# A change to a kernel

A Trainium2 kernel in Tile. Each change is traced through the code before it is run; then its result is given, and at the end why.

## The inputs

From the reference program:

~~~python
D_MODEL = 2048
BATCH = 1
SEQ = 256
DEPTH = 2
PLE_DIM = 256
POOL_EXPAND = 2
E_POOL = POOL_EXPAND * D_MODEL
POOL_WINDOWS = (2, 4, 8, 16)
N_POOL_GROUPS = len(POOL_WINDOWS)
G_POOL = E_POOL // N_POOL_GROUPS
N_HEADS = D_MODEL // 128
Q_RANK = 512
KV_RANK = 512
NOPE_DIM = 128
ROPE_DIM = 64
V_DIM = 128
QK_DIM = NOPE_DIM + ROPE_DIM
E_MLA = N_HEADS * V_DIM
ROPE_THETA = 10000.0
Q_BLOCK = 128
SM_SCALE = QK_DIM ** -0.5
NEG_INF = -1e30
EPS = 1e-6
N_POOL_LAYERS = (DEPTH + 1) // 2
N_MLA_LAYERS = DEPTH // 2
MLA_IN_DIM = Q_RANK + KV_RANK + ROPE_DIM + E_MLA
kernel_name = "hybrid_pool_mla_sandwich_ple"
_drawn_inputs = setup_inputs
def setup_inputs(seed: int = 0) -> dict:
    key = jax.random.key(seed)
    ks = jax.random.split(key, 24)
    f32 = jnp.float32
    def nrm(k, shape, fan_in):
        return jax.random.normal(k, shape, f32) * (fan_in ** -0.5)
    def gain(k, shape):
        return 1.0 + 0.02 * jax.random.normal(k, shape, f32)
    offs = jax.random.randint(ks[2], (BATCH, 1), 0, 1024, dtype=jnp.int32)
    positions = offs + jnp.arange(SEQ, dtype=jnp.int32)[None, :]
    return {
        "x": jax.random.normal(ks[0], (BATCH, SEQ, D_MODEL), f32),
        "p": jax.random.normal(ks[1], (DEPTH, BATCH, SEQ, PLE_DIM), f32),
        "positions": positions,
        "pre_norm": gain(ks[3], (DEPTH, D_MODEL)),
        "post_norm": gain(ks[4], (DEPTH, D_MODEL)),
        "pool_w_in": nrm(ks[5], (N_POOL_LAYERS, D_MODEL, 2 * E_POOL), D_MODEL),
        "pool_w_group": nrm(ks[6], (N_POOL_LAYERS, N_POOL_GROUPS, G_POOL, G_POOL), G_POOL),
        "pool_scale": gain(ks[7], (N_POOL_LAYERS, E_POOL)),
        "pool_w_out": nrm(ks[8], (N_POOL_LAYERS, E_POOL, D_MODEL), E_POOL),
        "mla_w_in": nrm(ks[9], (N_MLA_LAYERS, D_MODEL, MLA_IN_DIM), D_MODEL),
        "mla_q_norm": gain(ks[10], (N_MLA_LAYERS, Q_RANK)),
        "mla_w_uq": nrm(ks[11], (N_MLA_LAYERS, Q_RANK, N_HEADS * QK_DIM), Q_RANK),
        "mla_kv_norm": gain(ks[12], (N_MLA_LAYERS, KV_RANK)),
        "mla_w_ukv": nrm(ks[13], (N_MLA_LAYERS, KV_RANK, N_HEADS * (NOPE_DIM + V_DIM)), KV_RANK),
        "mla_w_out": nrm(ks[14], (N_MLA_LAYERS, E_MLA, D_MODEL), E_MLA),
        "ple_norm": gain(ks[15], (DEPTH, D_MODEL)),
        "ple_w_gate": nrm(ks[16], (DEPTH, D_MODEL, D_MODEL), D_MODEL),
        "ple_w_proj": nrm(ks[17], (DEPTH, PLE_DIM, D_MODEL), PLE_DIM),
    }
def setup_inputs(seed=0):
    import zlib
    import numpy as np
    out = dict(_drawn_inputs(seed))
    spreads = {}
    factors = {'post_norm': 2.795,
     'pool_scale': 3.28,
     'mla_q_norm': 5.408,
     'mla_kv_norm': 4.137,
     'ple_norm': 22.946}
    for name, (base, spread) in spreads.items():
        noise = np.random.default_rng([zlib.crc32(name.encode()), seed]).standard_normal(out[name].shape)
        drawn = base * np.exp(spread * noise) if base else spread * noise
        out[name] = __import__('jax').numpy.asarray(drawn.astype(out[name].dtype))
    for name, factor in factors.items():
        out[name] = (out[name] * factor).astype(out[name].dtype)
    return out
~~~

## The kernel

This version passes the check below.

~~~python
from contextlib import ExitStack
import numpy as np
import concourse.bass as bass
import concourse.tile as tile
from concourse import mybir
from concourse._compat import with_exitstack
F32 = mybir.dt.float32
F32R = mybir.dt.float32r
I32 = mybir.dt.int32
AF = mybir.ActivationFunctionType
ALU = mybir.AluOpType
AX = mybir.AxisListType
P = 128
D = 2048
T = 256
KD = D // P
E = 4096
GW = 1024
WINDOWS = (2, 4, 8, 16)
PLE = 256
H = 16
RQ = 512
RKV = 512
ROPE = 64
NOPE = 128
VD = 128
SM_SCALE = float((NOPE + ROPE) ** -0.5)
NEG = -1e30
EPS = 1e-6
THETA = 10000.0
PAD = 16
CH = 8
SLOTS = 56
N_TILES = 3248
KO_POOL = 4
KO_GATE = 5
KO_LAT = 5
KO_OUT = 5
TWO_PI = 6.283185307179586
C1 = 6.28125
C2 = 0.0019350051879882812
C3 = TWO_PI - C1 - C2
MAGIC = 12582912.0
V_PRE = (0, 80)
V_POST = (16, 96)
V_PLE = (32, 112)
V_SCALE = 48
V_Q = 128
V_KV = 132
NV = 136
K_INV = 0
K_SGN = 1
K_EDGE = (2, 3, 6, 13)
K_ID = 28
K_MASK = K_ID + P
NK = K_MASK + P
def _matrices(inp):
    mi = inp["mla_w_in"][0]
    kpe = mi[:, RQ + RKV : RQ + RKV + ROPE]
    uq = inp["mla_w_uq"][0].reshape(RQ, H, NOPE + ROPE)
    ukv = inp["mla_w_ukv"][0].reshape(RKV, H, NOPE + VD)
    w = {
        "pool_in": inp["pool_w_in"][0],
        "lat": mi[:, : RQ + RKV],
        "kpe": np.concatenate([kpe, kpe], 1),
        "mla_g": mi[:, RQ + RKV + ROPE :],
        "q_pe": uq[:, :, NOPE:].reshape(RQ, H * ROPE),
        "q_no": uq[:, :, :NOPE].reshape(RQ, H * NOPE),
        "k_no": ukv[:, :, :NOPE].reshape(RKV, H * NOPE),
        "v": ukv[:, :, NOPE:].reshape(RKV, H * VD),
        "out0": inp["pool_w_out"][0],
        "out1": inp["mla_w_out"][0],
    }
    for g in range(4):
        w[f"mix{g}"] = inp["pool_w_group"][0, g]
    for layer in range(2):
        w[f"proj{layer}"] = inp["ple_w_proj"][layer]
        w[f"gate{layer}"] = inp["ple_w_gate"][layer]
    return w
def _pack(inp, order):
    w = _matrices(inp)
    out = np.empty((N_TILES // CH, P, CH * P), np.float32)
    for i, (name, k, m) in enumerate(order):
        c, j = divmod(i, CH)
        out[c, :, j * P : (j + 1) * P] = w[name][k * P : (k + 1) * P, m * P : (m + 1) * P]
    return out
def _consts():
    c = np.zeros((P, NK), np.float32)
    inv = (THETA ** (-np.arange(0, ROPE, 2, dtype=np.float64) / ROPE)).astype(np.float32)
    c[:, K_INV] = np.tile(inv, 4)
    c[:, K_SGN] = np.tile(np.repeat(np.float32([-1.0, 1.0]), 32), 2)
    for w, at in zip(WINDOWS, K_EDGE):
        c[:, at : at + w - 1] = (w / np.arange(1, w, dtype=np.float64)).astype(np.float32)
    c[:, K_ID : K_ID + P] = np.eye(P, dtype=np.float32)
    q, k = np.arange(P)[:, None], np.arange(P)[None, :]
    c[:, K_MASK : K_MASK + P] = np.where(k <= q, 0.0, NEG).astype(np.float32)
    return c
@with_exitstack
def tile_trunk(ctx: ExitStack, tc: tile.TileContext, ws, xp, pp, pos, vec, cst, outT):
    nc = tc.nc
    n_chunks = ws.shape[0]
    one = ctx.enter_context(tc.tile_pool(name="one", bufs=1))
    wp = ctx.enter_context(tc.tile_pool(name="wp", bufs=1))
    ap = ctx.enter_context(tc.tile_pool(name="ap", bufs=1))
    psp = ctx.enter_context(tc.tile_pool(name="psp", bufs=8, space=bass.MemoryType.PSUM))
    uid = [0]
    def nm(s):
        uid[0] += 1
        return f"{s}_{uid[0]}"
    def matmul(*a, **k):
        tc.keep_in_program_order(nc.tensor.matmul(*a, **k))
    def transpose(*a):
        tc.keep_in_program_order(nc.tensor.transpose(*a))
    def act_tile(dt=F32R):
        return ap.tile([P, 2 * T], dt, tag="act", name=nm("act"), bufs=SLOTS)
    halves = {}
    def f_tile(kind):
        t = halves.pop(kind, None)
        if t is not None:
            return t[:, T:]
        t = halves[kind] = act_tile(F32)
        return t[:, :T]
    def own_tile(tag, bufs):
        return ap.tile([P, T], F32, tag=tag, name=nm(tag), bufs=bufs)
    def tmp_tile():
        return own_tile("tmp", 6)
    def ps_tile():
        return psp.tile([P, 2 * T], F32, tag="ps", name=nm("ps"))
    class Weights:
        AHEAD_LOAD = 4
        AHEAD_SPLIT = 3
        def __init__(self):
            self.order = []
            self.raw, self.hl = {}, {}
            self.loaded = self.cut_to = 0
        def load(self):
            c = self.loaded
            self.loaded += 1
            t = self.raw[c] = wp.tile([P, CH * P], F32, tag="raw", name=nm("raw"), bufs=5)
            n = 2 if c < 2 else 1
            s = CH * P // n
            for i in range(n):
                nc.sync.dma_start(t[:, i * s : (i + 1) * s], ws[c][:, i * s : (i + 1) * s])
        def cut(self):
            c = self.cut_to
            self.cut_to += 1
            t = self.raw.pop(c)
            hl = self.hl[c] = wp.tile([P, 2, CH * P], F32R, tag="hl", name=nm("hl"), bufs=6)
            n = 2 if c < 2 else 1
            s = CH * P // n
            for i in range(n):
                r = slice(i * s, (i + 1) * s)
                nc.scalar.copy(hl[:, 0, r], t[:, r])
                nc.vector.tensor_tensor(hl[:, 1, r], t[:, r], hl[:, 0, r].bitcast(F32), ALU.subtract)
        def take(self, *tiles):
            c, j = divmod(len(self.order), CH)
            n = len(tiles)
            assert j + n <= CH
            self.order += tiles
            if j == 0:
                self.hl.pop(c - 1, None)
                while self.loaded < min(n_chunks, c + self.AHEAD_LOAD + 1):
                    self.load()
                ahead = min(self.AHEAD_SPLIT, c)
                while self.cut_to < min(n_chunks, c + ahead + 1):
                    self.cut()
            r = slice(j * P, (j + n) * P)
            return self.hl[c][:, 0, r], self.hl[c][:, 1, r]
    W = Weights()
    vs = one.tile([P, NV], F32, name="vs")
    cs = one.tile([P, NK], F32, name="cs")
    ident = cs[:, K_ID : K_ID + P]
    ones = one.tile([P, P], F32, name="ones")
    nc.gpsimd.memset(ones, 1.0)
    mean_d = one.tile([P, 1], F32, name="mean_d")
    nc.gpsimd.memset(mean_d, 1.0 / D)
    mean_r = one.tile([P, 1], F32, name="mean_r")
    nc.gpsimd.memset(mean_r, 1.0 / RQ)
    def col(i):
        return vs[:, i : i + 1]
    def split(src, gain=None):
        t = act_tile()
        if gain is None:
            nc.scalar.copy(t[:, :T], src)
            nc.vector.tensor_tensor(t[:, T:], src, t[:, :T].bitcast(F32), ALU.subtract)
        else:
            nc.scalar.activation(t[:, :T], src, AF.Copy, scale=gain)
            nc.vector.scalar_tensor_tensor(
                t[:, T:], src, gain, t[:, :T].bitcast(F32), ALU.mult, ALU.subtract
            )
        return t
    def mm(ps, x, w, first, last):
        hi, lo = W.take(w)
        matmul(ps, hi, x, start=first, stop=False)
        matmul(ps[:, :T], lo, x[:, :T], start=False, stop=last)
    def linear(xs, name, m):
        ps = ps_tile()
        n = len(xs)
        for k, x in enumerate(xs):
            mm(ps, x, (name, k, m), k == 0, k == n - 1)
        return ps
    def linear_short(xs, name, m):
        ps = ps_tile()[:, :T]
        n = len(xs)
        for k, x in enumerate(xs):
            hi, lo = W.take((name, k, m))
            matmul(ps, hi, x[:, :T], start=k == 0, stop=False)
            matmul(ps, hi, x[:, T:], start=False, stop=False)
            matmul(ps, lo, x[:, :T], start=False, stop=k == n - 1)
        return ps
    def outer_step(pss, x, name, k, n):
        for m, ps in enumerate(pss):
            mm(ps, x, (name, k, m), k == 0, k == n - 1)
    def whole(ps, out):
        t = tmp_tile()
        nc.scalar.copy(t, ps[:, T:])
        nc.vector.tensor_tensor(out, ps[:, :T], t, ALU.add)
        return out
    def add_square(acc, t, first):
        if first:
            nc.scalar.activation(acc, t, AF.Square)
        else:
            s = tmp_tile()
            nc.scalar.activation(s, t, AF.Square)
            nc.vector.tensor_tensor(acc, acc, s, ALU.add)
    def small(dt=F32):
        return ap.tile([P, 2], dt, tag="small", name=nm("small"), bufs=8)
    def rstd_steps(accs, mean):
        ps = ps_tile()
        for b in range(2):
            for i, acc in enumerate(accs):
                matmul(
                    ps[:, b : b + 1], acc[:, b * P : (b + 1) * P], mean,
                    start=i == 0, stop=i == len(accs) - 1,
                )
        m = small()
        nc.vector.tensor_scalar(m, ps[:, 0:2], EPS, None, ALU.add)
        y = small(I32)
        nc.vector.tensor_scalar(y, m.bitcast(I32), -0.5, 1597463007.0, ALU.mult, ALU.add)
        y = y.bitcast(F32)
        for _ in range(3):
            t, u, z = small(), small(), small()
            nc.vector.tensor_tensor(t, y, y, ALU.mult)
            nc.vector.scalar_tensor_tensor(u, t, -0.5, m, ALU.mult, ALU.mult)
            nc.vector.scalar_tensor_tensor(z, u, 1.5, y, ALU.add, ALU.mult)
            y = z
        dg = own_tile("dg", 2)
        for b in range(2):
            nc.vector.tensor_scalar(dg[:, b * P : (b + 1) * P], ident, y[:, b : b + 1], None, ALU.mult)
        yield None
        ps = ps_tile()[:, :T]
        matmul(ps, ones, dg, start=True, stop=True)
        r = own_tile("rstd", 3)
        nc.scalar.copy(r, ps)
        yield r
    nc.sync.dma_start(vs, vec)
    x_t = []
    for j in range(KD // 2):
        t = act_tile(F32)
        x_t += [t[:, :T], t[:, T:]]
        if j == 0:
            nc.sync.dma_start(t[:, :T], xp[:, 0, :])
            W.load()
            nc.sync.dma_start(t[:, T:], xp[:, 1, :])
        else:
            nc.sync.dma_start(t, xp[:, 2 * j : 2 * j + 2, :])
        if j % 2 == 1:
            W.load()
    nc.scalar.dma_start(cs, cst)
    u_buf = [one.tile([P, PAD + T], F32, name=f"u{i}") for i in range(4)]
    for t in u_buf:
        nc.gpsimd.memset(t[:, :PAD], 0.0)
    n_u = [0]
    def pooled(ps, rs, g):
        w = WINDOWS[g]
        u = u_buf[n_u[0] % len(u_buf)]
        n_u[0] += 1
        t = whole(ps, tmp_tile())
        nc.vector.tensor_tensor(u[:, PAD:], t, rs, ALU.mult)
        s, n = u, PAD + T
        step = 1
        while step < w:
            z = ap.tile([P, PAD + T], F32, tag="win", name=nm("win"), bufs=3)
            lo = 2 * step - 1
            nc.vector.tensor_tensor(z[:, lo:], s[:, lo:], s[:, lo - step : n - step], ALU.add)
            s = z
            step *= 2
        e = K_EDGE[g]
        nc.vector.tensor_tensor(
            s[:, PAD : PAD + w - 1], s[:, PAD : PAD + w - 1], cs[:, e : e + w - 1], ALU.mult
        )
        d = tmp_tile()
        nc.vector.scalar_tensor_tensor(d, s[:, PAD:], 1.0 / w, u[:, PAD:], ALU.mult, ALU.subtract)
        return split(d)
    def silu_gate(ps, rs):
        t = whole(ps, tmp_tile())
        nc.vector.tensor_tensor(t, t, rs, ALU.mult)
        s = f_tile("sg")
        nc.scalar.activation(s, t, AF.Silu)
        return s
    xs, pss = [], [ps_tile() for _ in range(KO_POOL)]
    for k in range(KD):
        xs.append(split(x_t[k], col(V_PRE[0] + k)))
        outer_step(pss, xs[k], "pool_in", k, KD)
    acc = own_tile("acc", 2)
    for k in range(KD):
        add_square(acc, x_t[k], k == 0)
    rs = None
    gated = []
    for g in range(4):
        pl = []
        if g == 0:
            pss.append(linear(xs, "pool_in", KO_POOL))
            st = rstd_steps([acc], mean_d)
            next(st)
            pss.append(linear(xs, "pool_in", KO_POOL + 1))
            rs = next(st)
            for ps in pss:
                pl.append(pooled(ps, rs, g))
        while len(pl) < 8:
            pl.append(pooled(linear(xs, "pool_in", 8 * g + len(pl)), rs, g))
        sg = [silu_gate(linear(xs, "pool_in", 32 + 8 * g + i), rs) for i in range(8)]
        for i in range(8):
            ps = linear(pl, f"mix{g}", i)
            t = whole(ps, tmp_tile())
            nc.vector.scalar_tensor_tensor(t, t, col(V_SCALE + 8 * g + i), sg[i], ALU.mult, ALU.mult)
            gated.append(split(t))
    def load_p(layer):
        t = act_tile(F32)
        nc.sync.dma_start(t, pp[layer])
        return [split(t[:, :T]), split(t[:, T:])]
    def load_h():
        h = []
        for j in range(KD // 2):
            t = act_tile(F32)
            nc.sync.dma_start(t, xp[:, 2 * j : 2 * j + 2, :])
            h += [t[:, :T], t[:, T:]]
        return h
    pi = one.tile([P, T], I32, name="pi")
    nc.gpsimd.dma_start(pi, pos.partition_broadcast(P))
    cosT = one.tile([P, T], F32, name="cosT")
    sinT = one.tile([P, T], F32, name="sinT")
    def angles():
        a, n, nh, r = (tmp_tile() for _ in range(4))
        nc.vector.tensor_copy(a, pi)
        nc.vector.tensor_scalar(a, a, cs[:, K_INV : K_INV + 1], None, ALU.mult)
        nc.vector.tensor_scalar(n, a, 1.0 / TWO_PI, MAGIC, ALU.mult, ALU.add)
        nc.vector.tensor_scalar(n, n, -MAGIC, None, ALU.add)
        nc.vector.tensor_scalar(nh, n, MAGIC * 4096.0, None, ALU.add)
        nc.vector.tensor_scalar(nh, nh, -MAGIC * 4096.0, None, ALU.add)
        nc.vector.tensor_tensor(n, n, nh, ALU.subtract)
        for c in (C1, C2, C3):
            for q in (nh, n):
                nc.vector.scalar_tensor_tensor(a, q, -c, a, ALU.mult, ALU.add)
        pi_f = float(np.nextafter(np.float32(np.pi), np.float32(0)))
        nc.vector.tensor_scalar(a, a, pi_f, -pi_f, ALU.min, ALU.max)
        nc.scalar.activation(sinT, a, AF.Sin, scale=cs[:, K_SGN : K_SGN + 1])
        nc.vector.tensor_scalar(r, a, -1.0, None, ALU.mult)
        nc.vector.tensor_tensor(r, r, a, ALU.max)
        nc.vector.tensor_scalar(r, r, -1.0, TWO_PI / 4, ALU.mult, ALU.add)
        nc.scalar.activation(cosT, r, AF.Sin)
    def mixer_end(layer, src, h, pss):
        name = f"out{layer}"
        o, acc, sq = [], own_tile("acc", 2), None
        for m in range(KD):
            if m == 4:
                ps_ = load_p(layer)
            if m == 6 and h is None:
                h = load_h()
            if m == 8 and layer == 0:
                angles()
            t = f_tile("o")
            o.append(t)
            if m == KD - 1:
                ps = linear_short(src, name, m)
                sq = tmp_tile()
                nc.scalar.activation(sq, ps, AF.Square)
                nc.vector.tensor_copy(t, ps)
                continue
            whole(pss[m] if m < len(pss) else linear(src, name, m), t)
            add_square(acc, t, m == 0)
        proj = []
        def proj_tiles(n):
            for _ in range(n):
                t = f_tile("proj")
                nc.scalar.copy(t, linear_short(ps_, f"proj{layer}", len(proj)))
                proj.append(t)
        proj_tiles(2)
        st = rstd_steps([acc, sq], mean_d)
        next(st)
        proj_tiles(6)
        rs = next(st)
        proj_tiles(4)
        acc2 = own_tile("acc", 2)
        xs, pss = [], [ps_tile() for _ in range(KO_GATE)]
        for k in range(KD):
            t = tmp_tile()
            nc.vector.scalar_tensor_tensor(t, o[k], col(V_POST[layer] + k), rs, ALU.mult, ALU.mult)
            nc.vector.tensor_tensor(h[k], h[k], t, ALU.add)
            xs.append(split(h[k], col(V_PLE[layer] + k)))
            outer_step(pss, xs[k], f"gate{layer}", k, KD)
            if len(proj) < KD:
                proj_tiles(1)
        for k in range(KD):
            add_square(acc2, h[k], k == 0)
        st = rstd_steps([acc2], mean_d)
        acc3 = own_tile("acc", 2) if layer == 0 else None
        nxt = []
        pss.append(linear(xs, f"gate{layer}", KO_GATE))
        next(st)
        pss.append(linear(xs, f"gate{layer}", KO_GATE + 1))
        rs2 = next(st)
        for m in range(KD):
            last = m == KD - 1
            z = tmp_tile()
            if last:
                nc.vector.tensor_tensor(z, linear_short(xs, f"gate{layer}", m), rs2, ALU.mult)
            else:
                ps = pss[m] if m < len(pss) else linear(xs, f"gate{layer}", m)
                whole(ps, z)
                nc.vector.tensor_tensor(z, z, rs2, ALU.mult)
            nc.scalar.activation(z, z, AF.Sigmoid)
            nc.vector.tensor_tensor(z, proj[m], z, ALU.mult)
            nc.vector.tensor_tensor(h[m], h[m], z, ALU.add)
            if layer == 0:
                nxt.append(split(h[m], col(V_PRE[1] + m)))
                add_square(acc3, h[m], m == 0)
            else:
                nc.sync.dma_start(outT[m], h[m])
        return h, nxt, acc3
    h, xs, acc = mixer_end(0, gated, None, [])
    def rope(x, out):
        sw = tmp_tile()
        for b in range(4):
            s = b ^ 1
            nc.scalar.copy(sw[32 * b : 32 * b + 32, :], x[32 * s : 32 * s + 32, :])
        t = tmp_tile()
        nc.vector.tensor_tensor(t, x, cosT, ALU.mult)
        nc.vector.tensor_tensor(sw, sw, sinT, ALU.mult)
        nc.vector.tensor_tensor(out, t, sw, ALU.add)
        return out
    pss = [ps_tile() for _ in range(KO_LAT)]
    for k in range(KD):
        outer_step(pss, xs[k], "lat", k, KD)
    st = rstd_steps([acc], mean_d)
    pss.append(linear(xs, "lat", KO_LAT))
    next(st)
    pss.append(linear(xs, "lat", KO_LAT + 1))
    rs = next(st)
    lat, accs = [], [own_tile("acc", 2), own_tile("acc", 2)]
    def latent(m):
        ps = pss[m] if m < len(pss) else linear(xs, "lat", m)
        t = whole(ps, tmp_tile())
        z = f_tile("lat")
        nc.vector.tensor_tensor(z, t, rs, ALU.mult)
        add_square(accs[m // 4], z, m % 4 == 0)
        lat.append(z)
    for m in range(8):
        latent(m)
    def normed(i, r, gain):
        out = []
        for m in range(4):
            z = lat[4 * i + m]
            nc.vector.tensor_tensor(z, z, r, ALU.mult)
            out.append(split(z, col(gain + m)))
        return out
    t = whole(linear(xs, "kpe", 0), tmp_tile())
    kraw = f_tile("k")
    nc.vector.tensor_tensor(kraw, t, rs, ALU.mult)
    kro = f_tile("k")
    rope(kraw, kro)
    kpe = []
    for b in range(2):
        t = f_tile("kpe")
        o = P // 2 * (1 - b)
        nc.gpsimd.memset(t[o : o + P // 2, :], 0.0)
        i = P // 2 * b
        nc.scalar.copy(t[i : i + P // 2, :], kro[i : i + P // 2, :])
        kpe.append(t)
    sg = []
    def gates(n):
        for _ in range(n):
            sg.append(silu_gate(linear(xs, "mla_g", len(sg)), rs))
    gates(3)
    st = [rstd_steps([a], mean_r) for a in accs]
    next(st[0])
    next(st[1])
    gates(1)
    ql = normed(0, next(st[0]), V_Q)
    kvl = normed(1, next(st[1]), V_KV)
    gates(2)
    qr = []
    for m in range(8):
        t = whole(linear(ql, "q_pe", m), tmp_tile())
        qr.append(rope(t, f_tile("qr")))
    gates(H - len(sg))
    maskr = one.tile([P, P], F32R, name="maskr")
    nc.scalar.copy(maskr, cs[:, K_MASK : K_MASK + P])
    identr = one.tile([P, P], F32R, name="identr")
    nc.scalar.copy(identr, ident)
    v = {}
    BLOCKS = ((0, P), (P, 2 * P))
    def values(g):
        pss = [ps_tile(), ps_tile()]
        for k in range(4):
            hi, lo = W.take(*[("v", k, 4 * g + i) for i in range(4)])
            for b, ps in enumerate(pss):
                xh = kvl[k][:, b * P : (b + 1) * P]
                xl = kvl[k][:, T + b * P : T + (b + 1) * P]
                matmul(ps, xh, hi, start=k == 0, stop=False)
                matmul(ps, xl, hi, start=False, stop=False)
                matmul(ps, xh, lo, start=False, stop=k == 3)
        for b, ps in enumerate(pss):
            t = v[g, b] = act_tile(F32)
            nc.scalar.copy(t, ps)
    def scores(h, qn, kn):
        ps = ps_tile()
        for b, (o, n) in enumerate(BLOCKS):
            q = slice(b * P, (b + 1) * P)
            d = ps[:, o : o + n]
            matmul(d, qn[:, q], kn[:, :n], start=True, stop=False)
            matmul(d, qr[h // 2][:, q], kpe[h % 2][:, :n], start=False, stop=False)
            matmul(ps[:, o + n - P : o + n], identr, maskr, start=False, stop=True)
        mx = ap.tile([P, 2], F32, tag="mx", name=nm("mx"), bufs=4)
        sm = ap.tile([P, 2], F32, tag="mx", name=nm("mx"), bufs=4)
        pr = act_tile(F32)
        for b, (o, n) in enumerate(BLOCKS):
            nc.vector.tensor_reduce(mx[:, b : b + 1], ps[:, o : o + n], AX.X, ALU.max)
        nc.vector.tensor_scalar(mx, mx, -SM_SCALE, None, ALU.mult)
        for b, (o, n) in enumerate(BLOCKS):
            nc.scalar.activation(
                pr[:, o : o + n], ps[:, o : o + n], AF.Exp,
                bias=mx[:, b : b + 1], scale=SM_SCALE, accum_out=sm[:, b : b + 1],
            )
        nc.vector.reciprocal(sm, sm)
        for b, (o, n) in enumerate(BLOCKS):
            nc.vector.tensor_scalar(
                pr[:, o : o + n], pr[:, o : o + n], sm[:, b : b + 1], None, ALU.mult
            )
        return pr
    def flip(pr):
        ps = ps_tile()
        for b in range(3):
            transpose(ps[:, b * P : (b + 1) * P], pr[:, b * P : (b + 1) * P], ident)
        pt = act_tile(F32)
        nc.scalar.copy(pt[:, : 3 * P], ps[:, : 3 * P])
        return pt
    def attend(h, pt):
        po = ps_tile()[:, :T]
        g, c = divmod(h, 4)
        vc = slice(c * VD, (c + 1) * VD)
        matmul(po, v[g, 0][:, vc], pt[:, :T], start=True, stop=False)
        matmul(po[:, P:], v[g, 1][:, vc], pt[:, T : 3 * P], start=False, stop=True)
        z = tmp_tile()
        nc.vector.tensor_tensor(z, po, sg[h], ALU.mult)
        return split(z)
    gated = []
    pss = None
    n_out = 0
    def out_steps(n):
        nonlocal n_out
        for _ in range(n):
            outer_step(pss, gated[n_out], "out1", n_out, H)
            n_out += 1
    qn, kn, prs, pts = {}, {}, {}, {}
    for i in range(H + 2):
        if i < H:
            if i % 4 == 0:
                values(i // 4)
            qn[i] = whole(linear(ql, "q_no", i), f_tile("qn"))
        else:
            if i == H:
                pss = [ps_tile() for _ in range(KO_OUT)]
            out_steps(3)
        if i >= 3:
            gated.append(attend(i - 3, pts.pop(i - 3)))
        if 1 <= i <= H:
            prs[i - 1] = scores(i - 1, qn.pop(i - 1), kn.pop(i - 1))
        if i >= 2:
            pts[i - 2] = flip(prs.pop(i - 2))
        if i < H:
            kn[i] = whole(linear(kvl, "k_no", i), f_tile("kn"))
        else:
            out_steps(3)
    gated.append(attend(H - 1, pts.pop(H - 1)))
    out_steps(H - n_out)
    mixer_end(1, gated, h, pss)
    assert len(W.order) == N_TILES
    return W.order
def kernel(**inputs):
    import concourse.bacc as bacc
    from concourse.bass_utils import run_bass_kernel_spmd
    a = {n: np.asarray(v) for n, v in inputs.items()}
    def vec(x):
        return x.reshape(-1, P).T
    vecs = [
        a["pre_norm"][0], a["post_norm"][0], a["ple_norm"][0], a["pool_scale"][0],
        a["pre_norm"][1], a["post_norm"][1], a["ple_norm"][1], a["mla_q_norm"][0], a["mla_kv_norm"][0],
    ]
    arrays = {
        "xp": np.ascontiguousarray(a["x"][0].T.reshape(KD, P, T).transpose(1, 0, 2)),
        "pp": np.ascontiguousarray(a["p"][:, 0].transpose(0, 2, 1).reshape(2, 2, P, T).transpose(0, 2, 1, 3)),
        "pos": np.ascontiguousarray(a["positions"].reshape(T)),
        "vec": np.ascontiguousarray(np.concatenate([vec(x) for x in vecs], 1)),
        "cst": _consts(),
    }
    nc = bacc.Bacc("TRN2", target_bir_lowering=False, num_devices=1)
    ws = nc.dram_tensor("ws", (N_TILES // CH, P, CH * P), F32, kind="ExternalInput").ap()
    aps = [
        nc.dram_tensor(n, x.shape, mybir.dt.from_np(x.dtype), kind="ExternalInput").ap()
        for n, x in arrays.items()
    ]
    out = nc.dram_tensor("outT", (KD, P, T), F32, kind="ExternalOutput").ap()
    with tile.TileContext(nc, schedule_with_timeline_sim=True) as tc:
        order = tile_trunk(tc, ws, *aps, out)
    arrays["ws"] = _pack(a, order)
    r = run_bass_kernel_spmd(nc, [arrays], core_ids=[0])
    o = r.results[0]["outT"].reshape(D, T)
    return np.ascontiguousarray(o.T).reshape(1, T, D)
~~~

## The check

Each version is built for the chip and then run in the instruction-level simulator with its race detector on. The run must end, and the outputs must be finite and agree with the reference within bounds. A version can fail by a data race, a semaphore race, a deadlock, NaN or inf, wrong values, a read of memory that it has not written, or a refusal by the build. The simulator fills memory that was never written with NaN and refuses most reads of bytes that still belong to an earlier tile. Tile gives a tile its slot at its first write; tiles of one tag take their slots in the order in which the code first writes them, while other ready work may be reordered; a deadlock over slots is found when the kernel is built. The race detector takes semaphore waits and drains, with what follows from them, as order. Queue order serves between TensorE's matmuls and transposes, except in the row-tile case below; on another engine it does not order a compute instruction's write after an earlier compute instruction's read, whatever the distance. It also counts as data races, when nothing orders them, two engines on one PSUM bank and 32-partition quadrant, reads included; two matmuls from different row tiles of one tiling mode into one bank and quadrant; and two Pool instructions in which different Q7 cores both read or both write the same 16 partitions, the cores being counted from each operand's start partition. A wait on an engine's compute instruction covers its earlier compute instructions. Most reads of SBUF or PSUM bytes last written under another tensor's name are refused, padding included.

## Change 1, to the kernel above

~~~diff
--- before.py
+++ after.py
@@ -30,7 +30,7 @@
 THETA = 10000.0
 PAD = 16
 CH = 8
-SLOTS = 56
+SLOTS = 54
 N_TILES = 3248
 KO_POOL = 4
 KO_GATE = 5
@@ -107,10 +107,18 @@
     def nm(s):
         uid[0] += 1
         return f"{s}_{uid[0]}"
-    def matmul(*a, **k):
-        tc.keep_in_program_order(nc.tensor.matmul(*a, **k))
-    def transpose(*a):
-        tc.keep_in_program_order(nc.tensor.transpose(*a))
+    class InOrder:
+        def __init__(self, engine, on):
+            self.engine, self.on = engine, on
+        def __getattr__(self, op):
+            def emit(*a, **k):
+                i = getattr(self.engine, op)(*a, **k)
+                if self.on:
+                    tc.keep_in_program_order(i)
+            return emit
+    pe, act, dve = InOrder(nc.tensor, True), InOrder(nc.scalar, False), InOrder(nc.vector, False)
+    def in_order(on):
+        act.on = dve.on = on
     def act_tile(dt=F32R):
         return ap.tile([P, 2 * T], dt, tag="act", name=nm("act"), bufs=SLOTS)
     halves = {}
@@ -127,16 +135,17 @@
     def ps_tile():
         return psp.tile([P, 2 * T], F32, tag="ps", name=nm("ps"))
     class Weights:
-        AHEAD_LOAD = 4
-        AHEAD_SPLIT = 3
+        AHEAD_LOAD = 8
+        AHEAD_SPLIT = 5
         def __init__(self):
             self.order = []
             self.raw, self.hl = {}, {}
             self.loaded = self.cut_to = 0
+            self.pause = False
         def load(self):
             c = self.loaded
             self.loaded += 1
-            t = self.raw[c] = wp.tile([P, CH * P], F32, tag="raw", name=nm("raw"), bufs=5)
+            t = self.raw[c] = wp.tile([P, CH * P], F32, tag="raw", name=nm("raw"), bufs=4)
             n = 2 if c < 2 else 1
             s = CH * P // n
             for i in range(n):
@@ -145,13 +154,13 @@
             c = self.cut_to
             self.cut_to += 1
             t = self.raw.pop(c)
-            hl = self.hl[c] = wp.tile([P, 2, CH * P], F32R, tag="hl", name=nm("hl"), bufs=6)
+            hl = self.hl[c] = wp.tile([P, 2, CH * P], F32R, tag="hl", name=nm("hl"), bufs=7)
             n = 2 if c < 2 else 1
             s = CH * P // n
             for i in range(n):
                 r = slice(i * s, (i + 1) * s)
-                nc.scalar.copy(hl[:, 0, r], t[:, r])
-                nc.vector.tensor_tensor(hl[:, 1, r], t[:, r], hl[:, 0, r].bitcast(F32), ALU.subtract)
+                act.copy(hl[:, 0, r], t[:, r])
+                dve.tensor_tensor(hl[:, 1, r], t[:, r], hl[:, 0, r].bitcast(F32), ALU.subtract)
         def take(self, *tiles):
             c, j = divmod(len(self.order), CH)
             n = len(tiles)
@@ -161,9 +170,10 @@
                 self.hl.pop(c - 1, None)
                 while self.loaded < min(n_chunks, c + self.AHEAD_LOAD + 1):
                     self.load()
-                ahead = min(self.AHEAD_SPLIT, c)
-                while self.cut_to < min(n_chunks, c + ahead + 1):
-                    self.cut()
+                ahead = 1 if self.pause else min(self.AHEAD_SPLIT, c)
+                for _ in range(2):
+                    if self.cut_to < min(n_chunks, c + ahead + 1):
+                        self.cut()
             r = slice(j * P, (j + n) * P)
             return self.hl[c][:, 0, r], self.hl[c][:, 1, r]
     W = Weights()
@@ -181,77 +191,78 @@
     def split(src, gain=None):
         t = act_tile()
         if gain is None:
-            nc.scalar.copy(t[:, :T], src)
-            nc.vector.tensor_tensor(t[:, T:], src, t[:, :T].bitcast(F32), ALU.subtract)
+            act.copy(t[:, :T], src)
+            dve.tensor_tensor(t[:, T:], src, t[:, :T].bitcast(F32), ALU.subtract)
         else:
-            nc.scalar.activation(t[:, :T], src, AF.Copy, scale=gain)
-            nc.vector.scalar_tensor_tensor(
+            act.activation(t[:, :T], src, AF.Copy, scale=gain)
+            dve.scalar_tensor_tensor(
                 t[:, T:], src, gain, t[:, :T].bitcast(F32), ALU.mult, ALU.subtract
             )
         return t
     def mm(ps, x, w, first, last):
         hi, lo = W.take(w)
-        matmul(ps, hi, x, start=first, stop=False)
-        matmul(ps[:, :T], lo, x[:, :T], start=False, stop=last)
+        pe.matmul(ps, hi, x, start=first, stop=False)
+        pe.matmul(ps[:, :T], lo, x[:, :T], start=False, stop=last)
     def linear(xs, name, m):
         ps = ps_tile()
         n = len(xs)
         for k, x in enumerate(xs):
             mm(ps, x, (name, k, m), k == 0, k == n - 1)
         return ps
+    def mm_short(ps, x, w, first, last):
+        hi, lo = W.take(w)
+        pe.matmul(ps, hi, x[:, :T], start=first, stop=False)
+        pe.matmul(ps, hi, x[:, T:], start=False, stop=False)
+        pe.matmul(ps, lo, x[:, :T], start=False, stop=last)
     def linear_short(xs, name, m):
         ps = ps_tile()[:, :T]
-        n = len(xs)
         for k, x in enumerate(xs):
-            hi, lo = W.take((name, k, m))
-            matmul(ps, hi, x[:, :T], start=k == 0, stop=False)
-            matmul(ps, hi, x[:, T:], start=False, stop=False)
-            matmul(ps, lo, x[:, :T], start=False, stop=k == n - 1)
+            mm_short(ps, x, (name, k, m), k == 0, k == len(xs) - 1)
         return ps
     def outer_step(pss, x, name, k, n):
         for m, ps in enumerate(pss):
             mm(ps, x, (name, k, m), k == 0, k == n - 1)
     def whole(ps, out):
         t = tmp_tile()
-        nc.scalar.copy(t, ps[:, T:])
-        nc.vector.tensor_tensor(out, ps[:, :T], t, ALU.add)
+        act.copy(t, ps[:, T:])
+        dve.tensor_tensor(out, ps[:, :T], t, ALU.add)
         return out
     def add_square(acc, t, first):
         if first:
-            nc.scalar.activation(acc, t, AF.Square)
+            act.activation(acc, t, AF.Square)
         else:
             s = tmp_tile()
-            nc.scalar.activation(s, t, AF.Square)
-            nc.vector.tensor_tensor(acc, acc, s, ALU.add)
+            act.activation(s, t, AF.Square)
+            dve.tensor_tensor(acc, acc, s, ALU.add)
     def small(dt=F32):
         return ap.tile([P, 2], dt, tag="small", name=nm("small"), bufs=8)
     def rstd_steps(accs, mean):
         ps = ps_tile()
         for b in range(2):
             for i, acc in enumerate(accs):
-                matmul(
+                pe.matmul(
                     ps[:, b : b + 1], acc[:, b * P : (b + 1) * P], mean,
                     start=i == 0, stop=i == len(accs) - 1,
                 )
         m = small()
-        nc.vector.tensor_scalar(m, ps[:, 0:2], EPS, None, ALU.add)
+        dve.tensor_scalar(m, ps[:, 0:2], EPS, None, ALU.add)
         y = small(I32)
-        nc.vector.tensor_scalar(y, m.bitcast(I32), -0.5, 1597463007.0, ALU.mult, ALU.add)
+        dve.tensor_scalar(y, m.bitcast(I32), -0.5, 1597463007.0, ALU.mult, ALU.add)
         y = y.bitcast(F32)
         for _ in range(3):
             t, u, z = small(), small(), small()
-            nc.vector.tensor_tensor(t, y, y, ALU.mult)
-            nc.vector.scalar_tensor_tensor(u, t, -0.5, m, ALU.mult, ALU.mult)
-            nc.vector.scalar_tensor_tensor(z, u, 1.5, y, ALU.add, ALU.mult)
+            dve.tensor_tensor(t, y, y, ALU.mult)
+            dve.scalar_tensor_tensor(u, t, -0.5, m, ALU.mult, ALU.mult)
+            dve.scalar_tensor_tensor(z, u, 1.5, y, ALU.add, ALU.mult)
             y = z
         dg = own_tile("dg", 2)
         for b in range(2):
-            nc.vector.tensor_scalar(dg[:, b * P : (b + 1) * P], ident, y[:, b : b + 1], None, ALU.mult)
+            dve.tensor_scalar(dg[:, b * P : (b + 1) * P], ident, y[:, b : b + 1], None, ALU.mult)
         yield None
         ps = ps_tile()[:, :T]
-        matmul(ps, ones, dg, start=True, stop=True)
+        pe.matmul(ps, ones, dg, start=True, stop=True)
         r = own_tile("rstd", 3)
-        nc.scalar.copy(r, ps)
+        act.copy(r, ps)
         yield r
     nc.sync.dma_start(vs, vec)
     x_t = []
@@ -276,27 +287,27 @@
         u = u_buf[n_u[0] % len(u_buf)]
         n_u[0] += 1
         t = whole(ps, tmp_tile())
-        nc.vector.tensor_tensor(u[:, PAD:], t, rs, ALU.mult)
+        dve.tensor_tensor(u[:, PAD:], t, rs, ALU.mult)
         s, n = u, PAD + T
         step = 1
         while step < w:
             z = ap.tile([P, PAD + T], F32, tag="win", name=nm("win"), bufs=3)
             lo = 2 * step - 1
-            nc.vector.tensor_tensor(z[:, lo:], s[:, lo:], s[:, lo - step : n - step], ALU.add)
+            dve.tensor_tensor(z[:, lo:], s[:, lo:], s[:, lo - step : n - step], ALU.add)
             s = z
             step *= 2
         e = K_EDGE[g]
-        nc.vector.tensor_tensor(
+        dve.tensor_tensor(
             s[:, PAD : PAD + w - 1], s[:, PAD : PAD + w - 1], cs[:, e : e + w - 1], ALU.mult
         )
         d = tmp_tile()
-        nc.vector.scalar_tensor_tensor(d, s[:, PAD:], 1.0 / w, u[:, PAD:], ALU.mult, ALU.subtract)
+        dve.scalar_tensor_tensor(d, s[:, PAD:], 1.0 / w, u[:, PAD:], ALU.mult, ALU.subtract)
         return split(d)
     def silu_gate(ps, rs):
         t = whole(ps, tmp_tile())
-        nc.vector.tensor_tensor(t, t, rs, ALU.mult)
+        dve.tensor_tensor(t, t, rs, ALU.mult)
         s = f_tile("sg")
-        nc.scalar.activation(s, t, AF.Silu)
+        act.activation(s, t, AF.Silu)
         return s
     xs, pss = [], [ps_tile() for _ in range(KO_POOL)]
     for k in range(KD):
@@ -323,7 +334,7 @@
         for i in range(8):
             ps = linear(pl, f"mix{g}", i)
             t = whole(ps, tmp_tile())
-            nc.vector.scalar_tensor_tensor(t, t, col(V_SCALE + 8 * g + i), sg[i], ALU.mult, ALU.mult)
+            dve.scalar_tensor_tensor(t, t, col(V_SCALE + 8 * g + i), sg[i], ALU.mult, ALU.mult)
             gated.append(split(t))
     def load_p(layer):
         t = act_tile(F32)
@@ -342,23 +353,23 @@
     sinT = one.tile([P, T], F32, name="sinT")
     def angles():
         a, n, nh, r = (tmp_tile() for _ in range(4))
-        nc.vector.tensor_copy(a, pi)
-        nc.vector.tensor_scalar(a, a, cs[:, K_INV : K_INV + 1], None, ALU.mult)
-        nc.vector.tensor_scalar(n, a, 1.0 / TWO_PI, MAGIC, ALU.mult, ALU.add)
-        nc.vector.tensor_scalar(n, n, -MAGIC, None, ALU.add)
-        nc.vector.tensor_scalar(nh, n, MAGIC * 4096.0, None, ALU.add)
-        nc.vector.tensor_scalar(nh, nh, -MAGIC * 4096.0, None, ALU.add)
-        nc.vector.tensor_tensor(n, n, nh, ALU.subtract)
+        dve.tensor_copy(a, pi)
+        dve.tensor_scalar(a, a, cs[:, K_INV : K_INV + 1], None, ALU.mult)
+        dve.tensor_scalar(n, a, 1.0 / TWO_PI, MAGIC, ALU.mult, ALU.add)
+        dve.tensor_scalar(n, n, -MAGIC, None, ALU.add)
+        dve.tensor_scalar(nh, n, MAGIC * 4096.0, None, ALU.add)
+        dve.tensor_scalar(nh, nh, -MAGIC * 4096.0, None, ALU.add)
+        dve.tensor_tensor(n, n, nh, ALU.subtract)
         for c in (C1, C2, C3):
             for q in (nh, n):
-                nc.vector.scalar_tensor_tensor(a, q, -c, a, ALU.mult, ALU.add)
+                dve.scalar_tensor_tensor(a, q, -c, a, ALU.mult, ALU.add)
         pi_f = float(np.nextafter(np.float32(np.pi), np.float32(0)))
-        nc.vector.tensor_scalar(a, a, pi_f, -pi_f, ALU.min, ALU.max)
-        nc.scalar.activation(sinT, a, AF.Sin, scale=cs[:, K_SGN : K_SGN + 1])
-        nc.vector.tensor_scalar(r, a, -1.0, None, ALU.mult)
-        nc.vector.tensor_tensor(r, r, a, ALU.max)
-        nc.vector.tensor_scalar(r, r, -1.0, TWO_PI / 4, ALU.mult, ALU.add)
-        nc.scalar.activation(cosT, r, AF.Sin)
+        dve.tensor_scalar(a, a, pi_f, -pi_f, ALU.min, ALU.max)
+        act.activation(sinT, a, AF.Sin, scale=cs[:, K_SGN : K_SGN + 1])
+        dve.tensor_scalar(r, a, -1.0, None, ALU.mult)
+        dve.tensor_tensor(r, r, a, ALU.max)
+        dve.tensor_scalar(r, r, -1.0, TWO_PI / 4, ALU.mult, ALU.add)
+        act.activation(cosT, r, AF.Sin)
     def mixer_end(layer, src, h, pss):
         name = f"out{layer}"
         o, acc, sq = [], own_tile("acc", 2), None
@@ -374,8 +385,8 @@
             if m == KD - 1:
                 ps = linear_short(src, name, m)
                 sq = tmp_tile()
-                nc.scalar.activation(sq, ps, AF.Square)
-                nc.vector.tensor_copy(t, ps)
+                act.activation(sq, ps, AF.Square)
+                dve.tensor_copy(t, ps)
                 continue
             whole(pss[m] if m < len(pss) else linear(src, name, m), t)
             add_square(acc, t, m == 0)
@@ -383,8 +394,10 @@
         def proj_tiles(n):
             for _ in range(n):
                 t = f_tile("proj")
-                nc.scalar.copy(t, linear_short(ps_, f"proj{layer}", len(proj)))
+                act.copy(t, linear_short(ps_, f"proj{layer}", len(proj)))
                 proj.append(t)
+        in_order(True)
+        W.pause = True
         proj_tiles(2)
         st = rstd_steps([acc, sq], mean_d)
         next(st)
@@ -392,36 +405,44 @@
         rs = next(st)
         proj_tiles(4)
         acc2 = own_tile("acc", 2)
-        xs, pss = [], [ps_tile() for _ in range(KO_GATE)]
-        for k in range(KD):
-            t = tmp_tile()
-            nc.vector.scalar_tensor_tensor(t, o[k], col(V_POST[layer] + k), rs, ALU.mult, ALU.mult)
-            nc.vector.tensor_tensor(h[k], h[k], t, ALU.add)
-            xs.append(split(h[k], col(V_PLE[layer] + k)))
-            outer_step(pss, xs[k], f"gate{layer}", k, KD)
+        xs, pss = [], [ps_tile()[:, :T] for _ in range(KO_GATE)]
+        def close(k):
+            dve.scalar_tensor_tensor(
+                xs[k][:, T:], h[k], col(V_PLE[layer] + k), xs[k][:, :T].bitcast(F32), ALU.mult, ALU.subtract
+            )
+            for m, ps in enumerate(pss):
+                mm_short(ps, xs[k], (f"gate{layer}", k, m), k == 0, k == KD - 1)
             if len(proj) < KD:
                 proj_tiles(1)
         for k in range(KD):
+            t = tmp_tile()
+            dve.scalar_tensor_tensor(t, o[k], col(V_POST[layer] + k), rs, ALU.mult, ALU.mult)
+            dve.tensor_tensor(h[k], h[k], t, ALU.add)
+            xs.append(act_tile())
+            act.activation(xs[k][:, :T], h[k], AF.Copy, scale=col(V_PLE[layer] + k))
+            if k > 0:
+                close(k - 1)
+            if k == 1:
+                W.pause = False
+        close(KD - 1)
+        for k in range(KD):
             add_square(acc2, h[k], k == 0)
+        in_order(False)
         st = rstd_steps([acc2], mean_d)
         acc3 = own_tile("acc", 2) if layer == 0 else None
         nxt = []
-        pss.append(linear(xs, f"gate{layer}", KO_GATE))
+        for _ in range(2):
+            pss.append(linear_short(xs, f"gate{layer}", len(pss)))
         next(st)
-        pss.append(linear(xs, f"gate{layer}", KO_GATE + 1))
+        pss.append(linear_short(xs, f"gate{layer}", len(pss)))
         rs2 = next(st)
         for m in range(KD):
-            last = m == KD - 1
+            ps = pss[m] if m < len(pss) else linear_short(xs, f"gate{layer}", m)
             z = tmp_tile()
-            if last:
-                nc.vector.tensor_tensor(z, linear_short(xs, f"gate{layer}", m), rs2, ALU.mult)
-            else:
-                ps = pss[m] if m < len(pss) else linear(xs, f"gate{layer}", m)
-                whole(ps, z)
-                nc.vector.tensor_tensor(z, z, rs2, ALU.mult)
-            nc.scalar.activation(z, z, AF.Sigmoid)
-            nc.vector.tensor_tensor(z, proj[m], z, ALU.mult)
-            nc.vector.tensor_tensor(h[m], h[m], z, ALU.add)
+            dve.tensor_tensor(z, ps, rs2, ALU.mult)
+            act.activation(z, z, AF.Sigmoid)
+            dve.tensor_tensor(z, proj[m], z, ALU.mult)
+            dve.tensor_tensor(h[m], h[m], z, ALU.add)
             if layer == 0:
                 nxt.append(split(h[m], col(V_PRE[1] + m)))
                 add_square(acc3, h[m], m == 0)
@@ -433,11 +454,11 @@
         sw = tmp_tile()
         for b in range(4):
             s = b ^ 1
-            nc.scalar.copy(sw[32 * b : 32 * b + 32, :], x[32 * s : 32 * s + 32, :])
+            act.copy(sw[32 * b : 32 * b + 32, :], x[32 * s : 32 * s + 32, :])
         t = tmp_tile()
-        nc.vector.tensor_tensor(t, x, cosT, ALU.mult)
-        nc.vector.tensor_tensor(sw, sw, sinT, ALU.mult)
-        nc.vector.tensor_tensor(out, t, sw, ALU.add)
+        dve.tensor_tensor(t, x, cosT, ALU.mult)
+        dve.tensor_tensor(sw, sw, sinT, ALU.mult)
+        dve.tensor_tensor(out, t, sw, ALU.add)
         return out
     pss = [ps_tile() for _ in range(KO_LAT)]
     for k in range(KD):
@@ -452,7 +473,7 @@
         ps = pss[m] if m < len(pss) else linear(xs, "lat", m)
         t = whole(ps, tmp_tile())
         z = f_tile("lat")
-        nc.vector.tensor_tensor(z, t, rs, ALU.mult)
+        dve.tensor_tensor(z, t, rs, ALU.mult)
         add_square(accs[m // 4], z, m % 4 == 0)
         lat.append(z)
     for m in range(8):
@@ -461,12 +482,12 @@
         out = []
         for m in range(4):
             z = lat[4 * i + m]
-            nc.vector.tensor_tensor(z, z, r, ALU.mult)
+            dve.tensor_tensor(z, z, r, ALU.mult)
             out.append(split(z, col(gain + m)))
         return out
     t = whole(linear(xs, "kpe", 0), tmp_tile())
     kraw = f_tile("k")
-    nc.vector.tensor_tensor(kraw, t, rs, ALU.mult)
+    dve.tensor_tensor(kraw, t, rs, ALU.mult)
     kro = f_tile("k")
     rope(kraw, kro)
     kpe = []
@@ -475,7 +496,7 @@
         o = P // 2 * (1 - b)
         nc.gpsimd.memset(t[o : o + P // 2, :], 0.0)
         i = P // 2 * b
-        nc.scalar.copy(t[i : i + P // 2, :], kro[i : i + P // 2, :])
+        act.copy(t[i : i + P // 2, :], kro[i : i + P // 2, :])
         kpe.append(t)
     sg = []
     def gates(n):
@@ -495,9 +516,9 @@
         qr.append(rope(t, f_tile("qr")))
     gates(H - len(sg))
     maskr = one.tile([P, P], F32R, name="maskr")
-    nc.scalar.copy(maskr, cs[:, K_MASK : K_MASK + P])
+    act.copy(maskr, cs[:, K_MASK : K_MASK + P])
     identr = one.tile([P, P], F32R, name="identr")
-    nc.scalar.copy(identr, ident)
+    act.copy(identr, ident)
     v = {}
     BLOCKS = ((0, P), (P, 2 * P))
     def values(g):
@@ -507,52 +528,52 @@
             for b, ps in enumerate(pss):
                 xh = kvl[k][:, b * P : (b + 1) * P]
                 xl = kvl[k][:, T + b * P : T + (b + 1) * P]
-                matmul(ps, xh, hi, start=k == 0, stop=False)
-                matmul(ps, xl, hi, start=False, stop=False)
-                matmul(ps, xh, lo, start=False, stop=k == 3)
+                pe.matmul(ps, xh, hi, start=k == 0, stop=False)
+                pe.matmul(ps, xl, hi, start=False, stop=False)
+                pe.matmul(ps, xh, lo, start=False, stop=k == 3)
         for b, ps in enumerate(pss):
             t = v[g, b] = act_tile(F32)
-            nc.scalar.copy(t, ps)
+            act.copy(t, ps)
     def scores(h, qn, kn):
         ps = ps_tile()
         for b, (o, n) in enumerate(BLOCKS):
             q = slice(b * P, (b + 1) * P)
             d = ps[:, o : o + n]
-            matmul(d, qn[:, q], kn[:, :n], start=True, stop=False)
-            matmul(d, qr[h // 2][:, q], kpe[h % 2][:, :n], start=False, stop=False)
-            matmul(ps[:, o + n - P : o + n], identr, maskr, start=False, stop=True)
+            pe.matmul(d, qn[:, q], kn[:, :n], start=True, stop=False)
+            pe.matmul(d, qr[h // 2][:, q], kpe[h % 2][:, :n], start=False, stop=False)
+            pe.matmul(ps[:, o + n - P : o + n], identr, maskr, start=False, stop=True)
         mx = ap.tile([P, 2], F32, tag="mx", name=nm("mx"), bufs=4)
         sm = ap.tile([P, 2], F32, tag="mx", name=nm("mx"), bufs=4)
         pr = act_tile(F32)
         for b, (o, n) in enumerate(BLOCKS):
-            nc.vector.tensor_reduce(mx[:, b : b + 1], ps[:, o : o + n], AX.X, ALU.max)
-        nc.vector.tensor_scalar(mx, mx, -SM_SCALE, None, ALU.mult)
+            dve.tensor_reduce(mx[:, b : b + 1], ps[:, o : o + n], AX.X, ALU.max)
+        dve.tensor_scalar(mx, mx, -SM_SCALE, None, ALU.mult)
         for b, (o, n) in enumerate(BLOCKS):
-            nc.scalar.activation(
+            act.activation(
                 pr[:, o : o + n], ps[:, o : o + n], AF.Exp,
                 bias=mx[:, b : b + 1], scale=SM_SCALE, accum_out=sm[:, b : b + 1],
             )
-        nc.vector.reciprocal(sm, sm)
+        dve.reciprocal(sm, sm)
         for b, (o, n) in enumerate(BLOCKS):
-            nc.vector.tensor_scalar(
+            dve.tensor_scalar(
                 pr[:, o : o + n], pr[:, o : o + n], sm[:, b : b + 1], None, ALU.mult
             )
         return pr
     def flip(pr):
         ps = ps_tile()
         for b in range(3):
-            transpose(ps[:, b * P : (b + 1) * P], pr[:, b * P : (b + 1) * P], ident)
+            pe.transpose(ps[:, b * P : (b + 1) * P], pr[:, b * P : (b + 1) * P], ident)
         pt = act_tile(F32)
-        nc.scalar.copy(pt[:, : 3 * P], ps[:, : 3 * P])
+        act.copy(pt[:, : 3 * P], ps[:, : 3 * P])
         return pt
     def attend(h, pt):
         po = ps_tile()[:, :T]
         g, c = divmod(h, 4)
         vc = slice(c * VD, (c + 1) * VD)
-        matmul(po, v[g, 0][:, vc], pt[:, :T], start=True, stop=False)
-        matmul(po[:, P:], v[g, 1][:, vc], pt[:, T : 3 * P], start=False, stop=True)
+        pe.matmul(po, v[g, 0][:, vc], pt[:, :T], start=True, stop=False)
+        pe.matmul(po[:, P:], v[g, 1][:, vc], pt[:, T : 3 * P], start=False, stop=True)
         z = tmp_tile()
-        nc.vector.tensor_tensor(z, po, sg[h], ALU.mult)
+        dve.tensor_tensor(z, po, sg[h], ALU.mult)
         return split(z)
     gated = []
     pss = None
~~~

### Trace

1. The hunks in order.
   - `SLOTS` goes 56 to 54 (tag `act`).
   - `InOrder` wraps tensor, scalar and vector. Only `pe` is always chained; `act` and `dve` are chained between `in_order(True)` and `in_order(False)`.
   - `Weights`: `AHEAD_LOAD` 8, `AHEAD_SPLIT` 5, tag `raw` 5 to 4 buffers, tag `hl` 6 to 7, a `pause` flag, at most two cuts per chunk.
   - `split`, `mm`, `whole`, `add_square`, `rstd_steps`, `pooled`, `silu_gate` and `angles` change emitter names; `mm_short` is factored out.
   - `mixer_end`: the ordered region, the `pause`, gate accumulators as `ps_tile()[:, :T]`, a `close(k)` running one step behind, and after it two gate outputs before `next(st)` and one after. The final loop uses short products throughout.
   - The rest (`rope`, `latent`, `normed`, `values`, `scores`, `flip`, `attend`) are renames.

2. Space. Per partition, `act` loses 2 x 2048 = 4096 bytes, `raw` loses 1 x 4096, and `hl` gains 2 x 1024 x 4 = 8192. The net change is 0 bytes, so SBUF use equals that of the kernel before the change.

3. Does `act` still fit in 54? Its heaviest point in the pool layer is group 3 at the gates: `xs` 16, `gated` 24, `pl` 8 and `sg` 4 halves-pairs, making 52. At `out0`: `gated` 32, `o` 8, `h` 8, `p` at most 3, making 51. At the layer 0 gates: `xs` 16, `nxt` 16, `h` 8, `proj` 8, making 48. Late in attention, `gated` 12 with `h` 8, `ql`/`kvl` 8, `sg` 2, `qr` 4, `kpe` 1 and a few `v`, `qn`, `kn`, `pr`, `pt` stays below 54. No shortage appears here.

4. Can the weight stream lock? The preamble loads chunks 0 to 4 (j = 0, 1, 3, 5, 7) into 4 `raw` slots. Load 4 needs cut 0, which is written later in `take`. Cut 0 reads only raw 0, so it does not wait on load 4, and the load waits for its slot while other ready work goes on. The cuts by hand:
   - c=0 cuts 0
   - c=1 cuts 1, 2
   - c=2 cuts 3, 4
   - c=3 cuts 5, 6
   - c=4 cuts 7, 8
   - c=5 cuts 9, 10
   - then one per chunk

   Load n always waits on cut n-4, and cut n on load n, so the chain descends.

5. `hl`: cut c+5 takes the slot of chunk c-2, whose matmuls all precede in program order. With seven slots the backward dependency holds even inside the ordered region. Under `pause`, `ahead = 1` lets `cut_to` fall to c+2 at the least, so `self.hl[c]` exists at every `take`. After the pause two cuts per chunk catch up. At the tail `min(n_chunks, ...)` stops at 406.

6. Tile counts. Each gate product takes one weight tile per (k, m), short or long: 16 x 16 = 256. `proj_tiles` gives 2 + 6 + 4 = 12, then one in each of the first four `close` calls, 16 in all. `N_TILES` 3248 and the alignment of the four-tile `take` in `values` stand.

7. `close(k)`: the low half of `xs[k]` is written by `dve` before the `mm_short` that reads it; the high half and `h[k]` were written in the loop body before `close(k)` was called. `t[:, T:]` has its writer under the same tile. For k = 0 the body of k = 1 comes first, then `close(0)`; at the end `close(15)` runs. Every step is closed once, with `k == 0` starting and `k == KD - 1` stopping each group. The ordered ACT and DVE chains refer only to earlier work here, so no cycle comes from them.

8. PSUM arithmetic of those accumulators. `mm_short` adds hi·x_hi, hi·x_lo and lo·x_hi all into columns 0 to 255, which is the sum that `whole` formed from two halves. `dve.tensor_tensor(z, ps, rs2, ALU.mult)` has one PSUM input, and the Trainium skill's PSUM page allows a VectorE instruction one. Values agree.

9. PSUM slots next. `psp` has `bufs=8`, and `ps_tile` is [128, 512] fp32, one whole 2 KiB bank. The `[:, :T]` slice does not shrink the tile; the skill's PSUM page gives eight banks per partition, so eight tiles is all there is. `KO_GATE = 5` is printed unchanged. How many are live when the broadcast in `rstd_steps` is reached?
   - After `close(15)`: `pss[0..4]`, 5 banks.
   - `for _ in range(2): pss.append(linear_short(...))`: `len(pss)` 5 then 6, so 7 banks.
   - First `next(st)`: `ps = ps_tile()`, the 8th bank, holding the mean. It is released after `dve.tensor_scalar(m, ps[:, 0:2], ...)`.
   - `pss.append(linear_short(...))` with m = 7: takes the released bank, so 8 live.
   - `rs2 = next(st)`: `ps = ps_tile()[:, :T]`, then `pe.matmul(ps, ones, dg, ...)` needs a 9th.

10. Can one of the eight be released first? The only reader of each is `dve.tensor_tensor(z, ps, rs2, ALU.mult)` in the final loop. It reads `rs2`, written by `act.copy(r, ps)` from the very tile that has no bank. So the broadcast matmul waits for a release, the release waits for the `z` product, and the product waits for the broadcast.

11. Could reordering rescue it? Tiles of one tag are first written in code order, and `pe.matmul` is kept in program order, so the broadcast cannot overtake the matmuls of m = 7. In the earlier code the count there was 5 + 1 + 1 = 7, leaving the eighth bank for the broadcast. The latent section with `KO_LAT` 5 + 1 + 1 = 7 still has that spare, and the pool section holds 4 + 1 + 1 = 6.

12. Remaining places: `InOrder.__getattr__` forwards `copy`, `activation`, `reciprocal` and `transpose`; no caller uses a returned instruction. `act` and `dve` are defined before every use, and `ap` is not shadowed. The renames move no access.

13. Weighing. Weights, values, SBUF space and the ordered region hold. The bank cycle in layer 0's gate is present on every schedule and arises in slot allocation, so it should be met while the kernel is built, before any simulation. The forecast is a deadlock over the `ps` slots at `rs2 = next(st)`.

Verdict before the run: it deadlocks (chance of passing: 3 in 100).

### Result

The version deadlocked.

~~~text
DeadlockException: Deadlock detected!
Tile ps_1216_7075 (needed by I-7076, InstMatmult from kernel.py::115) is waiting for a slot of tag 'ps' of pool 'psp' (bufs=8); all of that tag's slots are held by ps_1104_6384, ps_1105_6385, ps_1106_6386, ps_1107_6387, ps_1108_6388, ps_1188_6870, ps_1193_6929, ps_1211_7016.
Tile hl_1251_7238 (needed by I-7239, InstTensorCopy from kernel.py::115) is waiting for a slot of tag 'hl' of pool 'wp' (bufs=7); all of that tag's slots are held by hl_1192_6902, hl_1195_6932, hl_1197_6961, hl_1213_7019, hl_1215_7048, hl_1243_7168, hl_1245_7197.
Tile raw_1252_7265 (needed by I-7266, InstDMACopy from kernel.py::152) is waiting for a slot of tag 'raw' of pool 'wp' (bufs=4); all of that tag's slots are held by raw_1214_7046, raw_1242_7166, raw_1244_7195, raw_1250_7236.
If the tiles on a line above must be live at the same time, raise bufs= for their tag or give some of them another tag.
  line 635, in kernel: with tile.TileContext(nc, schedule_with_timeline_sim=True) as tc:
~~~

## Trying a fix

Steps 9 to 11 found it: ps_1216 is the broadcast's ninth bank. ps_1104 to ps_1108 are the five outer accumulators; ps_1188, ps_1193 and ps_1211 are the three products. The hl and raw lines queue behind it. One early accumulator fewer keeps all three products.

~~~diff
--- before.py
+++ after.py
@@ -34,5 +34,5 @@
 N_TILES = 3248
 KO_POOL = 4
-KO_GATE = 5
+KO_GATE = 4
 KO_LAT = 5
 KO_OUT = 5
~~~

Four accumulators and two products make six banks, the mean seven; once it is released the third product makes seven, and the broadcast takes the eighth. Both layers share this code. Each gate still takes 256 weight tiles, so N_TILES holds, and no SBUF size changes. The order of weights shifts, but it is recorded and packed accordingly. What remains is a fault after layer 0's gate, in parts the build had not reached. Chance of passing: 88 in 100.

The patched version passed the check.

The run confirms that eight banks suffice in both layers, and that no second fault appears in this check; the patched version was not run on a chip. The patch cures the fault and adds no ordering. It gives up the fifth gate accumulator that filled alongside the normalisation steps, and keeps all three products around `next(st)`. Shortening the two-product loop instead was not tested. The latent section already has its spare bank.

## Why change 1 failed

The deciding rule is one slot per live tile of a tag: a tile keeps its slot until its last reader is done, whatever part of it is sliced. The limit is the code's `bufs=8`, and the Trainium skill's PSUM page gives eight 2 KiB banks per partition.

Before the change, one gate product stood on each side of the first `next(st)`. That left the eighth bank free for the matmul that produces `rs2`.

On a chip. The build stops while the instructions are being ordered, so no program exists and nothing reaches a chip.

The trace in hindsight. The forecast before the first run, a deadlock at the broadcast in layer 0's gate, was right. Steps 9 and 10 decided it, and step 11's comparison with the earlier code holds on recount.

The patched version keeps the 54 `act` slots and the new weight-stream settings and passes, so neither hid a fault in this check. The `hl` and `raw` waits in the message were likely consequences of the blocked matmul, since both went away with it.

To carry over. When outputs are computed early to cover a normalisation, count the PSUM tiles that only the normalised factor can release, and keep one slot of the tag free for the matmul that produces that factor. Slicing a tile to half its columns frees no slot.
